# A change to a kernel

A Trainium2 kernel in raw Bass. Each change is traced through the code before it is run; then its result is given, and at the end why.

## The inputs

From the reference program:

~~~python
D_MODEL = 1024
BATCH = 1
SEQ = 1024
DEPTH = 1
DEC_BATCH = 8
DEC_SEQ = 8
PAST_LEN = 256
PAGE_SIZE = 128
HEAD_DIM = 64
N_HEADS = D_MODEL // HEAD_DIM
H_A = (3 * N_HEADS) // 8
G_B = N_HEADS // 4
H_C = N_HEADS - H_A - G_B
W_A = H_A * HEAD_DIM
W_B = G_B * HEAD_DIM
W_C = H_C * HEAD_DIM
MIX_WIDTH = W_A + W_B + W_C
GDN_CONV = 4
GDN_CHUNK = 64
CHUNK = 128
FOX_QBLOCK = 128
D_FF = 2816
FFN_CONV = 3
N_IN = 4 * W_A + 2 * H_A + 2 * W_B + 3 * W_C + H_C
EPS = 1e-6
NEG_INF = -1e30
kernel_name = 'hymba_gdn_gmlp_fox_convffn_step'
~~~

## The kernel

This version passes the check below. Parts that the changes do not touch are left out, as marked.

~~~python
from contextlib import ExitStack
import concourse.bass as bass
import numpy as np
from concourse import mybir
F32 = mybir.dt.float32
BF16 = mybir.dt.bfloat16
F32R = mybir.dt.float32r
I32 = mybir.dt.int32
ACT = mybir.ActivationFunctionType
ALU = mybir.AluOpType
AX = mybir.AxisListType
P = 128
D = 1024
KD = D // P
SEQ = 1024
NT = SEQ // P
NBATCH = 8
SSEQ = 8
NSAMP = NBATCH * SSEQ
TOK = SEQ + NSAMP
HD = 64
H_A, G_B, H_C = 6, 4, 6
W_A, W_B, W_C = H_A * HD, G_B * HD, H_C * HD
PAIRS = H_A // 2
PAGE = 128
NPAGE = 2
NPOOL = 20
PAST = NPAGE * PAGE
# ... lines 29 to 35 left out
FT_C = 2 * W_C // P
FT = FT_A + FT_C + 1
TM_COLS = W_A + 2 * W_B + W_C
THIRD = 364
COLS = tuple((c, min(THIRD, TOK - c)) for c in range(0, TOK, THIRD))
REST = SEQ - 2 * THIRD
TM_PARTS = ((W_A, 2 * W_B), (0, W_A), (W_A + 2 * W_B, W_C))
NEG = -1e30
C_ID = 0
C_MASK = C_ID + P
C_TRI = C_MASK + P
C_TRI8 = C_TRI + P
# ... lines 48 to 56 stand in the diff
C_END = C_SEL9 + NSEQ
D_SEL = 0
D_LVL = D_SEL + 2 * H_A * P
D_BD = D_LVL + 2 * P
D_MASK = D_BD + P
D_MASK8 = D_MASK + 2 * P
D_END = D_MASK8 + 2 * NSAMP
def constants():
    c = np.zeros((P, C_END), np.float32)
    c[:, C_MASK:C_MASK + P] = np.where(np.arange(P)[None, :] <= np.arange(P)[:, None], 0.0, NEG)
    i, j = np.arange(P)[:, None], np.arange(P)[None, :]
    c[:, C_ID:C_ID + P] = i == j
    c[:, C_TRI:C_TRI + P] = j >= i
    c[:, C_TRI8:C_TRI8 + NSAMP] = ((j >= i) & (j // SSEQ == i // SSEQ))[:, :NSAMP]
    for q in range(4):
        for h in range(H_A):
            o = C_PAIR + (h // 2) * P + (h % 2) * HD
            c[32 * q + h, o:o + HD] = 1
            c[32 * q + h, C_ROW48 + h * SSEQ:C_ROW48 + (h + 1) * SSEQ] = 1
# ... lines 76 to 87 stand in the diff
        c[t, C_BLK + t // SSEQ] = 1
    c[0:HD, C_HALF] = c[HD:P, C_HALF + 1] = 1
    for h in range(H_A):
        for n, terms in enumerate(COMBINED):
            for r, w in terms:
# ... lines 93 to 125 left out
class Chain:
    def __init__(self, eng, sem, base=0):
        self.eng, self.sem, self.base, self.n = eng, sem, base, 0
    def link(self, ins, K=None):
        self.n += 1
        ins.then_inc(self.sem, 1)
        if K:
            wait_apart(self.eng, K, (self.sem, self.base + self.n))
        else:
            self.eng.wait_ge(self.sem, self.base + self.n)
def wait_apart(eng, K, *waits):
    waits = [(sem, n if isinstance(n, int) else eng.snap(eng.to_reg(n))) for sem, n in waits]
    eng.wait_ge(K.cst_in, 32)
    for sem, n in waits:
        eng.wait_ge(sem, n)
def after(eng, sem, n):
    if not (isinstance(n, int) and n <= 0):
        eng.wait_ge(sem, n)
def stage_semaphores(nc, own):
    taken = []
    def clear():
        nc.clear_and_free_semaphores(taken)
        nc.all_engine_barrier()
    own.callback(clear)
    def sem(name, ahead=0):
        taken.append(nc.alloc_semaphore(name=name))
        if ahead:
            nc.sync.sem_inc(taken[-1], ahead)
        return taken[-1]
    return sem
# ... lines 156 to 177 left out
def token_projection(nc, ctx, K):
    with ExitStack() as own:
        sem = stage_semaphores(nc, own)
        sb = lambda n, s, d=F32: own.enter_context(nc.sbuf_tensor(n, s, d))
# ... lines 182 to 184 left out
        FIRST = 4
# ... lines 186 to 208 left out
        st = sb("tp_st", [P, 6])
# ... lines 210 to 230 left out
        block = own.enter_context(nc.Block())
# ... lines 232 to 236 left out
        def _(sp):
# ... lines 238 to 252 left out
            def v_store(t):
                sp.wait_ge(z_out, 2 * NTT + t + 1)
                sp.dma_start(K.v_out[cols(t)], vs[0:ROWS[t], t % 2]).then_inc(v_out[t % 2], 16)
                sp.dma_start(K.scr_v[cols(t)], vs[0:ROWS[t], t % 2]).then_inc(v_out[t % 2], 16)
# ... lines 257 to 259 left out
            sp.dma_start(K.cst[:], K.cst_d).then_inc(K.cst_in, 16)
# ... lines 261 to 266 left out
            for dst, src in ((gn[:], K.gn_d.broadcast_to([P, HD])), (lng[:], K.lng_d.broadcast_to([P, W_B])),
                             (lnb[:], K.lnb_d.broadcast_to([P, W_B])), (wsT[:], K.wsT_d), (wsT8[:], K.wsT8_d),
                             (bs[:], K.bs_d)):
                sp.dma_start(dst, src).then_inc(small_in, 16)
# ... lines 271 to 311 left out
        def _(pool):
# ... lines 313 to 318 left out
            def norm(t):
# ... lines 320 to 330 left out
            def lo(t):
# ... lines 332 to 339 left out
            def split(r):
                s, i = r // 4, r % 4
                n = TM_PARTS[s][1]
                pool.wait_ge(whi_set, r + 1)
                pool.tensor_tensor(weights(s)[:, 1, 2 * i:2 * i + 2], raw[:, r % 2, :, 0:n], weights(s)[:, 0, 2 * i:2 * i + 2],
                                   ALU.subtract).then_inc(wlo_p, 1)
# ... lines 346 to 454 left out
            def split(r):
                s, i = r // 4, r % 4
                n = TM_PARTS[s][1]
                act.wait_ge(raw_in[r % 2], 16 * (r // 2 + 1))
                if s == 2:
                    act.wait_ge(z_mm, NTT)
                act.activation(weights(s)[:, 0, 2 * i:2 * i + 2], raw[:, r % 2, :, 0:n], ACT.Copy).then_inc(whi_set, 1)
# ... lines 462 to 497 left out
        def _(dve):
# ... lines 499 to 508 left out
            def split(r):
                s, i = r // 4, r % 4
                n = TM_PARTS[s][1]
                dve.wait_ge(whi_set, r + 1)
                dve.tensor_tensor(weights(s)[:, 1, 2 * i:2 * i + 2], raw[:, r % 2, :, 0:n], weights(s)[:, 0, 2 * i:2 * i + 2],
                                  ALU.subtract).then_inc(wlo_d, 1)
# ... lines 515 to 522 left out
            def h(t):
# ... lines 524 to 528 left out
                else:
                    chain = Chain(dve, h_chain)
                    for n, (o, a, b, op) in enumerate(made):
                        ins = dve.tensor_tensor(o, a, b, op)
# ... lines 533 to 584 left out
def feature_projection(nc, ctx, K):
    with ExitStack() as own:
        sem = stage_semaphores(nc, own)
        sb = lambda n, s, d=F32: own.enter_context(nc.sbuf_tensor(n, s, d))
# ... lines 589 to 602 left out
        bias = sb("fp_bias", [P, 2])
# ... lines 604 to 608 left out
        ps = [own.enter_context(nc.psum_tensor(f"fp_ps{i}", [P, 3, 512], F32)) for i in range(2)]
# ... lines 610 to 625 left out
        block = own.enter_context(nc.Block())
        @block.sync
        def _(sp):
# ... lines 629 to 665 left out
        def _(pe):
            def norm(a, p):
# ... lines 668 to 717 left out
        def _(pool):
# ... lines 719 to 724 left out
            def split(i):
                pool.wait_ge(w_hi_set, i + 1)
                after(pool, fm_mm, i - 1)
                pool.tensor_tensor(w_lo[:, i % 2], wf[:, i % 2], w_hi[:, i % 2], ALU.subtract).then_inc(w_lo_set, 1)
# ... lines 729 to 741 left out
        def _(act):
            act.wait_ge(zero_set, 3)
            def split(i):
                act.wait_ge(w_in[i % 2], 16 * (i // 2 + 1))
                after(act, fm_mm, i - 1)
                act.activation(w_hi[:, i % 2], wf[:, i % 2], ACT.Copy).then_inc(w_hi_set, 1)
# ... lines 748 to 750 left out
            def evict(i):
# ... lines 752 to 757 left out
                act.activation(zs[:, k, :, TAPS_A - 1:], ps[1 - k][:, 2, REST:REST + NSAMP].rearrange("p (b s) -> p b s", s=SSEQ),
                               ACT.Copy).then_inc(fm_out, 1)
# ... lines 760 to 770 left out
            chain = Chain(act, row_act)
# ... lines 772 to 779 left out
            act.sem_inc(fm_out, 1)
# ... lines 781 to 792 left out
            for c in range(FT_C):
# ... lines 794 to 801 left out
                act.activation(K.qkc[:, c, SEQ:TOK], ps[i % 2][:, 2, REST:REST + NSAMP], ACT.Copy, scale=scale).then_inc(fm_out, 1)
# ... lines 803 to 807 left out
            act.activation(K.gl[:], psR[:, 0:PAIRS * 16].rearrange("p (j n) -> p j n", j=PAIRS), ACT.Exp).then_inc(fin, 1)
        @block.vector
        def _(dve):
            dve.wait_ge(small_in, 80)
            def conv(i):
                k = i % 2
                chain = Chain(dve, conv_chain, i * 6)
# ... lines 815 to 819 left out
                for tap in range(TAPS_A):
                    w = cw[:, i, tap:tap + 1]
                    a, b = zp[:, k, tap:tap + SEQ], zs[:, k, :, tap:tap + SSEQ]
                    if tap == 0:
                        one = dve.tensor_scalar(yp, a, w, None, ALU.mult)
                        two = dve.tensor_scalar(ys, b, w, None, ALU.mult)
                    else:
                        one = dve.scalar_tensor_tensor(yp, a, w, yp, ALU.mult, ALU.add)
                        two = dve.scalar_tensor_tensor(ys, b, w, ys, ALU.mult, ALU.add)
                    if tap < TAPS_A - 1:
                        one.then_inc(conv_chain, 1)
# ... lines 831 to 833 left out
            def norm(a):
# ... lines 835 to 839 left out
            chain = Chain(dve, row_dve)
# ... lines 841 to 868 left out
def forgetting_attention(nc, ctx, K):
    with ExitStack() as own:
        sem = stage_semaphores(nc, own)
        sb = lambda n, s, d=F32: own.enter_context(nc.sbuf_tensor(n, s, d))
        UNITS = PAIRS * NT
        QC = 2 * P
        nb = sb("fa_nb", [P, 2, 2, SEQ])
        pb = sb("fa_p", [P, 2, 2, SEQ])
        pt = sb("fa_pt", [P, 2, 2, NT, QC])
        st = sb("fa_st", [P, 2, 2, 4])
        dg = sb("fa_dg", [P, 2, 2, P])
        c16 = sb("fa_c16", [P, 2 * P], BF16)
        psS = [own.enter_context(nc.psum_tensor(f"fa_psS{i}", [P, SEQ], F32)) for i in range(2)]
        psT = [own.enter_context(nc.psum_tensor(f"fa_psT{i}", [P, 4, P], F32)) for i in range(2)]
        psO = [own.enter_context(nc.psum_tensor(f"fa_psO{i}", [P, 512], F32)) for i in range(2)]
# ... lines 884 to 890 stand in the diff
                for b in range(0, u % NT + 1, 4):
                    groups.append((u, hh, b, min(4, u % NT + 1 - b)))
        group_of = {g[:3]: n for n, g in enumerate(groups)}
        on_dve = [n % 2 == 1 for n in range(len(groups))]
        done_act = [sum(not d for d in on_dve[:n + 1]) for n in range(len(groups))]
        done_dve = [sum(on_dve[:n + 1]) for n in range(len(groups))]
        block = own.enter_context(nc.Block())
# ... lines 898 to 902 left out
        def spread(eng, n):
# ... lines 904 to 908 left out
            dst, src = pt[:, hh, q % 2, b:b + size, (i % 2) * P:(i % 2 + 1) * P], psT[n % 2][:, 0:size, :]
            if on_dve[n]:
                eng.tensor_copy(dst, src).then_inc(pt_dve, 1)
            else:
                eng.activation(dst, src, ACT.Copy).then_inc(pt_act, 1)
        def output(eng, q, hh):
            j, m = q // (NT // 2), q % (NT // 2)
            at = rows_of[hh], 5 + j, slice(m * QC, (m + 1) * QC)
            src = psO[hh][rows_of[hh], 0:QC]
            if eng is nc.scalar:
                eng.wait_ge(pv_mm, 2 * q + hh + 1)
                eng.activation(K.h_hi[at], src, ACT.Copy).then_inc(o_act, 1)
            else:
                eng.wait_ge(o_act, 2 * q + hh + 1)
                eng.tensor_tensor(K.h_lo[at], src, K.h_hi[at], ALU.subtract).then_inc(o_dve, 1)
        def mine(u, dve):
# ... lines 925 to 935 stand in the diff
                j, i = u // NT, u % NT
                n = (i + 1) * P
                after(pe, max_set, 2 * u)
                for c in range(0, n, 512):
                    w = min(512, n - c)
                    for hh in range(2):
                        r = rows_of[hh]
                        pe.matmul(psS[hh][:, c:c + w], K.qkc[r, j, i * P:(i + 1) * P], K.qkc[r, PAIRS + j, c:c + w],
                                  start=True, stop=(c + w < n))
                for hh in range(2):
                    pe.matmul(psS[hh][:, i * P:n], c16[:, 0:P], c16[:, P:2 * P], start=False, stop=True).then_inc(s_mm, 1)
# ... lines 947 to 957 left out
            def values(q):
# ... lines 959 to 964 left out
                for b in range(2 * m + 2):
                    c = P if b == 2 * m + 1 else 0
                    for hh in range(2):
                        last = pe.matmul(psO[hh][rows_of[hh], c:QC], K.vx[:, b, (2 * j + hh) * HD:(2 * j + hh + 1) * HD], pt[:, hh, q % 2, b, c:QC],
# ... lines 969 to 975 stand in the diff
                if 1 <= u <= UNITS:
# ... lines 977 to 982 stand in the diff
                n = (u % NT + 1) * P
# ... lines 984 to 1006 stand in the diff
                n = (i + 1) * P
                if i == 0:
                    dve.wait_ge(nb_in[j % 2], 32 * (j // 2 + 1))
                dve.wait_ge(s_mm, 2 * u + hh + 1)
                if u >= 2:
                    dve.wait_ge(t_mm, group_of[u - 2, hh, i_last(u - 2)] + 1)
                chain.link(dve.tensor_tensor_reduce(pb[:, u % 2, hh, 0:n], psS[hh][:, 0:n], nb[:, j % 2, hh, 0:n], 1.0, -3e38,
                                                    ALU.add, ALU.max, st[:, u % 2, hh, 0:1]))
                dve.tensor_scalar(st[:, u % 2, hh, 1:2], st[:, u % 2, hh, 0:1], -1.0, None, ALU.mult).then_inc(max_set, 1)
            def i_last(u):
                return (u % NT) // 4 * 4
            def scale(u, hh):
# ... lines 1019 to 1028 stand in the diff
                if u < UNITS:
                    scale(u, 0)
                    scale(u, 1)
# ... lines 1032 to 1199 stand in the diff
        sb = lambda n, s, d=F32: own.enter_context(nc.sbuf_tensor(n, s, d))
        H, G3, NP, NG = H_A, 3, NT + 1, (NT + 2) // 2
        SEQ_OF = [NT] + list(range(NT))
        SIZE = [NSAMP] + [P] * NT
        START = [t * P for t in SEQ_OF]
# ... lines 1205 to 1219 left out
        T = sb("dr_T", [P, 2, H, P])
# ... lines 1221 to 1223 left out
        R = sb("dr_R", [P, H, HD])
# ... lines 1225 to 1236 left out
        Q = {(0, 0): bank[0], (1, 0): bank[1], (0, 1): bank[2], (1, 1): bank[3]}
        bank_k, bank_v = bank[4], bank[5]
        A, B = bank[0:2], bank[2:4]
        C = bank[4:8]
# ... lines 1241 to 1254 left out
        block = own.enter_context(nc.Block())
# ... lines 1256 to 1259 left out
        def substitute(eng, g):
            nb = H * blocks(GROUP[g][0]) * len(GROUP[g])
            k = g % 2
            chain = Chain(eng, sub_chain, 30 * g)
# ... lines 1264 to 1277 left out
        def _(sp):
            sp.dma_start(dc[:], K.dcst_d).then_inc(dc_in, 16)
            def load(i):
                n, c0 = SIZE[i], START[i]
                after(sp, g_mm, 4 * (i - 2))
                sp.dma_start(stg[:, i % 3, :, 0:n], K.scr_qkv[:, :, c0:c0 + n]).then_inc(g_in[i % 3], 16)
# ... lines 1284 to 1303 left out
            def spread(g):
                sp.wait_ge(t_out[g], 32)
                for i in GROUP[g]:
                    n, nb = SIZE[i], blocks(i)
                    for w in range(2):
                        src = K.scr_T[w, i, 0:H * nb].rearrange("(h b) (r c) -> h b r c", h=H, r=16)
                        sp.dma_start(td[0:n, i, w], src.rearrange("h b r c -> (b r) h c")).then_inc(td_in[g], 16)
# ... lines 1311 to 1364 left out
        def _(pool):
# ... lines 1366 to 1373 left out
            def expand(i, w):
                n, nb = SIZE[i], blocks(i)
                dst = (T, TT)[w][0:n, i % 2, :, 0:n].rearrange("p h (b c) -> p h b c", c=16)
                src = td[0:n, i, w].unsqueeze(2).broadcast_to([n, H, nb, 16])
# ... lines 1378 to 1396 left out
            def norm(i):
                n = SIZE[i]
                pool.wait_ge(red_set, i + 1)
                pool.tensor_scalar(ss[0:n, 1], ss[0:n, 0], 1.0 / HD, EPS, ALU.mult, ALU.add).then_inc(rn_chain, 1)
# ... lines 1401 to 1418 left out
            for i in range(NP):
                if i:
                    pool.wait_ge(s_set, i)
                    pool.tensor_tensor(S2[:], S[:], K.gl[:, :, i - 1:i].broadcast_to([P, PAIRS, HD]), ALU.mult).then_inc(s2_set, 1)
# ... lines 1423 to 1432 left out
        def _(pe):
# ... lines 1434 to 1441 left out
            def decays(i):
                n, c0 = SIZE[i], START[i]
                mask = mk16 if n == P else mk8
                for b, (e, x, nh) in enumerate(BANK):
                    after(pe, la_set, 4 * (i - 1) + b + 1)
                    ps = Q[e, x]
                    pe.matmul(ps[0:n, 0:2 * nh * n], id16[0:n, 0:n], mask[:, 0:2 * nh, :], start=True, stop=False)
                    for y in range(nh):
                        h = 4 * x + 2 * y + e
                        for a in range(2):
                            c = (2 * y + a) * n
                            o = D_SEL + (2 * h + a) * P
                            last = pe.matmul(ps[0:n, c:c + n], dc[:, o:o + n], K.rows[:, c0:c0 + n], start=False,
                                             stop=(y == nh - 1 and a == 1))
                    last.then_inc(e_mm, 1)
# ... lines 1457 to 1827 left out
def output_projection(nc, ctx, K):
    with ExitStack() as own:
        sem = stage_semaphores(nc, own)
        sb = lambda n, s, d=F32: own.enter_context(nc.sbuf_tensor(n, s, d))
# ... lines 1832 to 1844 left out
        psO = [own.enter_context(nc.psum_tensor(f"op_psO{i}", [P, D], F32)) for i in range(2)]
# ... lines 1846 to 1851 left out
        block = own.enter_context(nc.Block())
# ... lines 1853 to 1855 left out
        def _(sp):
            for kk in range(KD):
                after(sp, wlo_set, kk - 1)
                sp.dma_start(raw[:, kk % 2], K.w_out_d[:, kk]).then_inc(raw_in[kk % 2], 16)
                if kk == 1:
                    for t in range(2):
                        sp.dma_start(xt[:, t], K.x[cols(t)]).then_inc(x_in[t], 16)
                if kk == 3:
                    sp.dma_start(gp[:], K.gpost_d[0:1].broadcast_to([P, D])).then_inc(g_in, 16)
                    sp.dma_start(gg[:, 0], K.scr[0:1, 2 * D:3 * D].broadcast_to([P, D])).then_inc(g_in, 16)
                    for b in range(NBATCH):
                        sp.dma_start(gg[b * SSEQ:(b + 1) * SSEQ, 1], K.scr[b + 1:b + 2, 2 * D:3 * D].broadcast_to([SSEQ, D]))\
                            .then_inc(g_in, 16)
            for t in range(2, NTT):
                sp.wait_ge(x1_set, t - 1)
                sp.dma_start(xt[0:ROWS[t], t % 2], K.x[cols(t)]).then_inc(x_in[t % 2], 16)
# ... lines 1872 to 1942 left out
        def _(dve):
# ... lines 1944 to 1960 left out
            def h2(t):
# ... lines 1962 to 1966 left out
                else:
                    chain = Chain(dve, h2_chain)
                    for n, (o, a, b, op) in enumerate(made):
                        ins = dve.tensor_tensor(o, a, b, op)
# ... lines 1971 to 1978 left out
def ffn_up(nc, ctx, K, yT):
    with ExitStack() as own:
        sem = stage_semaphores(nc, own)
        sb = lambda n, s, d=F32: own.enter_context(nc.sbuf_tensor(n, s, d))
# ... lines 1983 to 1993 left out
        ps = [own.enter_context(nc.psum_tensor(f"fu_ps{i}", [P, 3, 512], F32)) for i in range(2)]
# ... lines 1995 to 1998 left out
        block = own.enter_context(nc.Block())
# ... lines 2000 to 2006 left out
        def _(sp):
            for k in range(RING):
                sp.dma_start(wu[:, k], K.w_up_d[k]).then_inc(w_in[k], 16)
            sp.dma_start(prev[:], K.fprev_d).then_inc(small_in, 16)
            sp.dma_start(cw[:], K.fconv_d).then_inc(small_in, 16)
            with sp.Fori(1, NTILE // RING) as i:
                for k in range(RING):
                    sp.wait_ge(w_lo_set, RING * (i - 1) + k + 1)
                    sp.dma_start(wu[:, k], K.w_up_d[bass.ds(RING * i + k, 1)].rearrange("a p k n -> (a p) k n"))\
                        .then_inc(w_in[k], 16)
            sp.wait_ge(copied, 2 * NTILE + 1)
            sp.dma_start(K.p_fconv, pst[:]).then_inc(st_out, 16)
            sp.dma_start(K.s_fconv, prev[:]).then_inc(st_out, 16)
            sp.wait_ge(st_out, 32)
        @block.tensor
        def _(pe):
            def tile(i, slot):
                pe.wait_ge(w_hi_set, i + 1)
                after(pe, out, i - 1)
                for kk in range(KD):
                    for h in (K.h_hi, K.h_lo):
                        for n, (c, size) in enumerate(COLS):
                            pe.matmul(ps[slot][:, n, 0:size], w_hi[:, slot, kk, :], h[:, kk, c:c + size],
                                      start=(kk == 0 and h is K.h_hi), stop=False)
                pe.wait_ge(w_lo_set, i + 1)
                for kk in range(KD):
                    for n, (c, size) in enumerate(COLS):
                        last = pe.matmul(ps[slot][:, n, 0:size], w_lo[:, slot, kk, :], K.h_hi[:, kk, c:c + size],
                                         start=False, stop=(kk == KD - 1))
                last.then_inc(mm, 1)
            pairs(pe, tile)
# ... lines 2038 to 2041 left out
            def split(i, k):
                pool.wait_ge(w_hi_set, i + 1)
                after(pool, mm, i - 1)
                pool.tensor_tensor(w_lo[:, k], wu[:, k], w_hi[:, k], ALU.subtract).then_inc(w_lo_set, 1)
# ... lines 2046 to 2065 left out
        def _(act):
            act.wait_ge(zero_set, 2)
            def split(i, k):
                act.wait_ge(w_in[k], 8 * (i - k) + 16)
                after(act, mm, i - 1)
                act.activation(w_hi[:, k], wu[:, k], ACT.Copy).then_inc(w_hi_set, 1)
# ... lines 2072 to 2095 left out
        def _(dve):
            dve.wait_ge(small_in, 32)
            def conv(j, k):
                i = 2 * j + k
                chain = Chain(dve, chain_s, i * 4)
# ... lines 2101 to 2105 left out
                for tap in range(TAPS_F):
                    w = flat(cw[:, bass.ds(i, 1), tap:tap + 1])
                    a, b = zp[:, k, tap:tap + SEQ], zs[:, k, :, tap:tap + SSEQ]
                    if tap == 0:
                        one = dve.tensor_scalar(yp, a, w, None, ALU.mult)
                        two = dve.tensor_scalar(ys, b, w, None, ALU.mult)
                    else:
                        one = dve.scalar_tensor_tensor(yp, a, w, yp, ALU.mult, ALU.add)
                        two = dve.scalar_tensor_tensor(ys, b, w, ys, ALU.mult, ALU.add)
                    if tap < TAPS_F - 1:
                        one.then_inc(chain_s, 1)
# ... lines 2117 to 2129 left out
def ffn_down(nc, ctx, K, yT):
    with ExitStack() as own:
        sem = stage_semaphores(nc, own)
        sb = lambda n, s, d=F32: own.enter_context(nc.sbuf_tensor(n, s, d))
        RING = 2
        NPASS, TP = 3, 3
# ... lines 2136 to 2148 left out
        ps = [own.enter_context(nc.psum_tensor(f"fd_ps{i}", [P, D], F32)) for i in range(TP)]
# ... lines 2150 to 2153 left out
        block = own.enter_context(nc.Block())
# ... lines 2155 to 2158 left out
        def _(sp):
            def load(f, k, g):
                after(sp, lo_set, g - RING + 1)
                sp.dma_start(wd[:, k], K.w_down_d[bass.ds(f, 1)].rearrange("a p n -> (a p) n")).then_inc(w_in[k], 16)
            load(0, 0, 0)
            load(1, 1, 1)
            sp.dma_start(gp[:], K.gpost_d[1:2].broadcast_to([P, D])).then_inc(g_in, 16)
            sp.dma_start(gg[:, 0], K.scr[0:1, 5 * D:6 * D].broadcast_to([P, D])).then_inc(g_in, 16)
# ... lines 2167 to 2196 left out
        def _(pool):
            pool.memset(mhalf[:], -0.5).then_inc(half_set, 1)
            pool.wait_ge(half_set, 1)
            def part(f, k, g, p):
                w = width(p)[0]
                after(pool, mm, g - 1)
                pool.tensor_copy(y_hi[:, k, 0:w], flat(yT[:, bass.ds(f, 1), p * W:p * W + w])).then_inc(y_hi_set, 1)
            def finish(p, n, rows):
                t, k = TP * p + n, n
                pool.wait_ge(sq_set, t + 1)
                pool.tensor_scalar(ss[0:rows, k, 1:2], ss[0:rows, k, 0:1], 1.0 / D, EPS, ALU.mult, ALU.add)\
                    .then_inc(r_chain, 1)
                pool.wait_ge(r_chain, t + 1)
                pool.tensor_tensor(ss[0:rows, k, 2:3], ss[0:rows, k, 1:2], mhalf[0:rows], ALU.pow).then_inc(r_set, 1)
            slices(pool, part, finish)
        @block.tensor
        def _(pe):
# ... lines 2214 to 2238 left out
        def _(act):
            def part(f, k, g, p):
                act.wait_ge(w_in[k], 8 * (g - k) + 16)
                after(act, mm, g - 1)
                act.activation(w_hi[:, k], wd[:, k], ACT.Copy).then_inc(w_hi_set, 1)
# ... lines 2244 to 2260 left out
        def _(dve):
            def part(f, k, g, p):
# ... lines 2263 to 2267 left out
                dve.tensor_tensor(w_lo[:, k], wd[:, k], w_hi[:, k], ALU.subtract).then_inc(lo_set, 1)
# ... lines 2269 to 2279 left out
            def late(p):
                dve.wait_ge(out_chain, TP * (p + 1))
                dve.wait_ge(x_in, 16 * TP * (p + 1))
                for n, rows in enumerate(width(p)[1]):
                    dve.tensor_tensor(yo[0:rows, n], yo[0:rows, n], x1[0:rows, n], ALU.add).then_inc(out_set, 1)
            slices(dve, part, finish, late)
def build(nc, A, O):
    K = Kernel()
    with ExitStack() as ctx:
        sb = lambda stack, n, s, d=F32, side="left": stack.enter_context(nc.sbuf_tensor(n, s, d, side=side))
        sem = lambda n: ctx.enter_context(nc.semaphore(n))
        K.x, K.cT, K.w_ada, K.b_ada, K.cst_d, K.gpre_d = A["x"], A["cT"], A["w_ada"], A["b_ada"], A["cst"], A["gpre"]
        K.dcst_d = A["dcst"]
        K.w_tm_d, K.gn_d, K.lng_d, K.lnb_d, K.wsT_d, K.wsT8_d, K.bs_d = (A[n] for n in "w_tm gn lng lnb wsT wsT8 bs".split())
        K.w_fm_d, K.gprev_d, K.gconv_d, K.bias_d, K.reset_d = (A[n] for n in "w_fm gprev gconv bias reset".split())
        K.page_table, K.ckT, K.cv, K.clf, K.s0_d = (A[n] for n in "page_table ckT cv clf s0".split())
        K.w_out_d, K.gpost_d, K.w_up_d, K.fprev_d, K.fconv_d, K.w_down_d = (
            A[n] for n in "w_out gpost w_up fprev fconv w_down".split())
        K.y, K.v_out, K.chunk_v, K.p_gconv, K.s_gconv, K.k_out, K.logf_out, K.p_S, K.s_S, K.p_fconv, K.s_fconv = (
            O[n] for n in "y v chunk_v p_gconv s_gconv k logf p_S s_S p_fconv s_fconv".split())
        K.scr = nc.dram_tensor("scr_mod", (NSEQ, 6 * D), F32).ap()
        K.scr_x = nc.dram_tensor("scr_x1", (TOK, D), F32).ap()
        K.scr_tok = nc.dram_tensor("scr_tok", (TOK, W_A + W_B), F32).ap()
        K.scr_qkv = nc.dram_tensor("scr_qkv", (P, FT_A, TOK), F32).ap()
        scr_la = nc.dram_tensor("scr_la", (NT + 1, 2, H_A * (P * P + P)), F32).ap()
        K.la_at = lambda i, n, a: head_squares(scr_la[i, a], n)
        K.la_blocks = lambda i, n: diagonal_blocks(scr_la[i, 1], n)
        K.scr_T = nc.dram_tensor("scr_T", (2, NT + 1, 8 * H_A, 256), F32).ap()
        K.scr_v = nc.dram_tensor("scr_v", (TOK, W_C), F32).ap()
        K.scr_nd = nc.dram_tensor("scr_nd", (H_C, SEQ), F32).ap()
        K.cst_in = sem("cst_in")
        with ExitStack() as mixer, ExitStack() as up:
            K.h_hi, K.h_lo = (sb(up, n, [P, KD, TOK], F32R) for n in ("h_hi", "h_lo"))
            K.cst = sb(mixer, "cst", [P, C_END], side="right")
# ... lines 2314 to 2316 left out
            K.ident, K.tri = K.cst[:, C_ID:C_ID + P], K.cst[:, C_TRI:C_TRI + P]
            K.tri8 = K.cst[0:NSAMP, C_TRI8:C_TRI8 + NSAMP]
            token_projection(nc, ctx, K)
            with ExitStack() as mix:
                K.rows = sb(mix, "rows", [P, TOK])
                K.tm = sb(mix, "tm", [P, NT + 1, 5 * H_A])
                K.ec = sb(mix, "ec", [P, NT + 1, 3 * H_A])
                K.gl = sb(mix, "gl", [P, PAIRS, 16])
# ... lines 2325 to 2334 stand in the diff
            with ExitStack() as ffn:
                yT = sb(ffn, "yT", [P, KF, TOK], side="right")
                ffn_up(nc, ctx, K, yT)
                up.close()
                ffn_down(nc, ctx, K, yT)
# ... lines 2340 to 2342 left out
def diagonal_blocks(ap, n):
    step = 16 * n + 16
    rows = ap[0:H_A * (n // 16) * step].rearrange("(q x) -> q x", x=step)[:, 0:16 * n]
# ... lines 2346 to 2351 left out
def kernel(**inputs):
# ... lines 2353 to 2362 left out
    bias = np.zeros((P, 2), np.float32)
# ... lines 2364 to 2371 left out
    before = lambda s: np.ascontiguousarray(s.reshape(*s.shape[:2], -1, P).transpose(3, 2, 0, 1))
    arrays = {
# ... lines 2374 to 2383 left out
        "wsT8": np.tile(ws[:, :SSEQ, :SSEQ].transpose(2, 0, 1), (NBATCH, 1, NBATCH)),
# ... lines 2385 to 2407 left out
    rows = lambda v: v.transpose(2, 1, 0).reshape(1, 1, v.shape[2], -1)
# ... lines 2409 to 2412 left out
    lf = r["logf"].T
    c = lambda v: np.ascontiguousarray(v)
    pg, smp = (1, 1, NT, P), (1, NBATCH, SSEQ)
# ... lines 2416 to 2424 left out
~~~

## The check

Each version is built for the chip and then run in the instruction-level simulator with its race detector on. The run must end, and the outputs must be finite and agree with the reference within bounds. A version can fail by a data race, a semaphore race, a deadlock, NaN or inf, wrong values, a read of memory that it has not written, or a refusal by the build. The simulator fills memory that was never written with NaN and refuses most reads of bytes that still belong to an earlier tile.

## Change 1, to the kernel above

~~~diff
--- before.py
+++ after.py
@@ -48,9 +48,7 @@
 C_PAIR = C_TRI8 + NSAMP
 C_ROW48 = C_PAIR + PAIRS * P
 C_CAUS = C_ROW48 + H_C * SSEQ
-C_OWN = C_CAUS + NBATCH * NSAMP
-C_PICK = C_OWN + W_C
-C_BLK = C_PICK + SSEQ
+C_BLK = C_CAUS + SSEQ
 C_HALF = C_BLK + NBATCH
 C_COMB = C_HALF + 2
 C_SEL9 = C_COMB + 5 * H_A
@@ -76,12 +74,8 @@
     for h in range(H_C):
         for q in range(SSEQ):
             r = h * SSEQ + q
-            caus = np.full((NBATCH, NBATCH, SSEQ), NEG, np.float32)
-            for b in range(NBATCH):
-                caus[b, b, :q + 1] = 0
-            c[r, C_CAUS:C_CAUS + NBATCH * NSAMP] = caus.reshape(-1)
-            c[r, C_OWN + h * HD:C_OWN + (h + 1) * HD] = 1
-            c[r, C_PICK + q] = 1
+            c[r, C_CAUS:C_CAUS + SSEQ] = NEG
+            c[r, C_CAUS:C_CAUS + q + 1] = 0
     for n in range(NSEQ):
         c[n::32, C_SEL9 + n] = 1
     for t in range(NSAMP):
@@ -884,7 +878,27 @@
         c16_set, s_mm, at_chain, max_set, p_set, t_mm, pt_act, pt_dve, pv_mm, dg_set, o_act, o_dve = (
             sem("fa_" + n) for n in "c16_set s_mm at_chain max_set p_set t_mm pt_act pt_dve pv_mm dg_set o_act o_dve".split())
         nb_in = [sem("fa_nb_in0"), sem("fa_nb_in1")]
+        R = H_C * SSEQ
+        KEYS = PAST + SSEQ
+        table = sb("ca_table", [1, NBATCH * NPAGE], I32)
+        kp = sb("ca_k", [P, 2, PAIRS, PAST])
+        vp = sb("ca_v", [P, 2, NPAGE, W_C])
+        vo = sb("ca_vo", [SSEQ, 2, W_C])
+        dn = sb("ca_dn", [R, 2, KEYS])
+        qb = sb("ca_q", [P, 2, PAIRS, R])
+        pc = sb("ca_p", [R, KEYS])
+        ptc = sb("ca_pt", [P, NPAGE + 1, R])
+        stc = sb("ca_st", [R, 4])
+        dgc = sb("ca_dg", [R, R])
+        own48 = sb("ca_own48", [R, NBATCH, SSEQ])
+        (table_in, ca_clear, ca_q, own_mm, own_set, ca_dn, ca_s, ca_max, ca_p, ca_dg, ca_t, ca_pt, ca_v, ca_hi, ca_lo) = (
+            sem("ca_" + n) for n in "table_in clear q own_mm own_set dn s max p dg t pt v hi lo".split())
+        page_in = [sem("ca_page_in0"), sem("ca_page_in1")]
+        LOADS = 16 * (3 * NPAGE + 1)
+        FIRST = 2
+        OUT = 512 - PAIRS * NSAMP
         rows_of = [slice(0, HD), slice(HD, P)]
+        free = [(psO[1], rows_of[0]), (psO[0], rows_of[1])]
         groups = []
         for u in range(UNITS):
             for hh in range(2):
@@ -925,11 +939,40 @@
             return [n for n, g in enumerate(groups) if g[0] == u and on_dve[n] == dve]
         @block.sync
         def _(sp):
-            for j in range(PAIRS):
+            def decays(j):
                 for hh in range(2):
-                    if j >= 2:
-                        sp.wait_ge(max_set, 2 * NT * (j - 1))
+                    after(sp, max_set, 2 * NT * (j - 1))
                     sp.dma_start(nb[:, j % 2, hh], K.scr_nd[2 * j + hh:2 * j + hh + 1].broadcast_to([P, SEQ])).then_inc(nb_in[j % 2], 16)
+            def pages(b):
+                k, t = b % 2, SEQ + b * SSEQ
+                after(sp, ca_v, b - 1)
+                for pg in range(NPAGE):
+                    v = sp.value_load(table[0:1, b * NPAGE + pg:b * NPAGE + pg + 1], min_val=0, max_val=NPOOL - 1)
+                    rows = slice(pg * PAGE, (pg + 1) * PAGE)
+                    sp.dma_start(kp[:, k, :, rows], K.ckT[bass.ds(v, 1)].rearrange("a p j n -> (a p) j n")).then_inc(page_in[k], 16)
+                    sp.dma_start(vp[:, k, pg, :], K.cv[bass.ds(v, 1)].rearrange("a p n -> (a p) n")).then_inc(page_in[k], 16)
+                    src = K.clf[bass.ds(v, 1)].rearrange("a p n -> (a p) n").unsqueeze(1).broadcast_to([H_C, SSEQ, PAGE])
+                    sp.dma_start(dn[:, k, rows], src).then_inc(page_in[k], 16)
+                sp.dma_start(vo[:, k], K.scr_v[t:t + SSEQ]).then_inc(page_in[k], 16)
+            sp.dma_start(table[:], K.page_table).then_inc(table_in, 16)
+            decays(0)
+            sp.wait_ge(table_in, 16)
+            pages(0)
+            decays(1)
+            for b in range(1, NBATCH):
+                pages(b)
+                if b == 3:
+                    decays(2)
+        @block.gpsimd
+        def _(pool):
+            pool.memset(qb[:], 0.0).then_inc(ca_clear, 1)
+            pool.wait_ge(ca_clear, 1)
+            for b in range(NBATCH):
+                t = SEQ + b * SSEQ
+                after(pool, ca_s, b - 1)
+                for h in range(H_C):
+                    r = rows_of[h % 2]
+                    pool.tensor_copy(qb[r, b % 2, h // 2, h * SSEQ:(h + 1) * SSEQ], K.qkc[r, h // 2, t:t + SSEQ]).then_inc(ca_q, 1)
         @block.tensor
         def _(pe):
             def scores(u):
@@ -969,7 +1012,39 @@
                                          start=(b == 0), stop=(b == 2 * m + 1))
                         if b == 2 * m + 1:
                             last.then_inc(pv_mm, 1)
+            def scores_c(b):
+                pe.wait_ge(page_in[b % 2], LOADS * (b // 2 + 1))
+                pe.wait_ge(ca_q, H_C * (b + 1))
+                if b == 0:
+                    pe.wait_ge(own_set, 1)
+                ps = psO[1][0:R]
+                for w, c in ((PAST, 0), (SSEQ, PAST)):
+                    for j in range(PAIRS):
+                        k = kp[:, b % 2, j, :] if c == 0 else K.qkc[:, PAIRS + j, SEQ + b * SSEQ:SEQ + (b + 1) * SSEQ]
+                        last = pe.matmul(ps[:, c:c + w], qb[:, b % 2, j, :], k, start=(j == 0), stop=(j == PAIRS - 1))
+                last.then_inc(ca_s, 1)
+            def turn_c(b):
+                pe.wait_ge(ca_dg, b + 1)
+                for c in range(2 * NPAGE):
+                    ps, rows = free[c % 2]
+                    pe.matmul(ps[rows, c // 2 * R:(c // 2 + 1) * R], pc[:, c * HD:(c + 1) * HD], dgc[:], start=True, stop=True)
+                pe.matmul(psO[1][0:SSEQ, NPAGE * R:(NPAGE + 1) * R], pc[:, PAST:KEYS], dgc[:], start=True, stop=True).then_inc(ca_t, 1)
+            def values_c(b):
+                pe.wait_ge(ca_pt, 3 * (b + 1))
+                for j in range(PAIRS):
+                    for c in range(NPAGE + 1):
+                        for e in range(2):
+                            h = 2 * j + e
+                            ps, rows = free[e]
+                            n = P if c < NPAGE else SSEQ
+                            v = (vp[:, b % 2, c] if c < NPAGE else vo[:, b % 2])[:, h * HD:(h + 1) * HD]
+                            o = OUT + j * NSAMP + b * SSEQ
+                            last = pe.matmul(ps[rows, o:o + SSEQ], v, ptc[0:n, c, h * SSEQ:(h + 1) * SSEQ],
+                                             start=(c == 0), stop=(c == NPAGE))
+                last.then_inc(ca_v, 1)
             pe.wait_ge(c16_set, 1)
+            pe.matmul(psO[1][0:R, 0:NSAMP], K.cst[64:64 + H_C, C_ROW48:C_ROW48 + R], K.rows[64:64 + H_C, SEQ:TOK], start=True, stop=True)\
+                .then_inc(own_mm, 1)
             for u in range(UNITS + 2):
                 if u < UNITS:
                     scores(u)
@@ -977,6 +1052,9 @@
                     turn(u - 1)
                 if u >= 3 and u % 2 == 1:
                     values((u - 3) // 2)
+                b, step = divmod(u - FIRST, 3)
+                if 0 <= b < NBATCH:
+                    (scores_c, turn_c, values_c)[step](b)
         @block.scalar
         def _(act):
             def exp(u, hh):
@@ -984,23 +1062,39 @@
                 act.wait_ge(max_set, 2 * u + hh + 1)
                 p = pb[:, u % 2, hh, 0:n]
                 act.activation(p, p, ACT.Exp, bias=st[:, u % 2, hh, 1:2], accum_out=st[:, u % 2, hh, 2:3]).then_inc(p_set, 1)
-            for u in range(UNITS + 1):
-                before = mine(u - 1, False) if u else []
+            def exp_c(b):
+                act.wait_ge(ca_max, b + 1)
+                act.activation(pc[:], pc[:], ACT.Exp, bias=stc[:, 1:2], accum_out=stc[:, 2:3]).then_inc(ca_p, 1)
+            def spread_c(b):
+                act.wait_ge(ca_t, b + 1)
+                after(act, ca_v, b)
+                for ps, rows in free:
+                    act.activation(ptc[rows, 0:NPAGE], ps[rows, 0:NPAGE * R].rearrange("p (c r) -> p c r", c=NPAGE), ACT.Copy)\
+                        .then_inc(ca_pt, 1)
+                act.activation(ptc[0:SSEQ, NPAGE], psO[1][0:SSEQ, NPAGE * R:(NPAGE + 1) * R], ACT.Copy).then_inc(ca_pt, 1)
+            for u in range(UNITS + 2):
+                before = mine(u - 1, False) if 0 < u <= UNITS else []
                 half = len(before) // 2
                 for hh in range(2):
                     if u < UNITS:
                         exp(u, hh)
                     for n in (before[:half], before[half:])[hh]:
                         spread(act, n)
+                if (u - FIRST) % 3 == 2 and 0 <= (u - FIRST) // 3 < NBATCH:
+                    spread_c((u - FIRST) // 3)
                 if u >= 3 and u % 2 == 1:
                     output(act, (u - 3) // 2, 0)
                     output(act, (u - 3) // 2, 1)
-            output(act, UNITS // 2 - 1, 0)
-            output(act, UNITS // 2 - 1, 1)
+                b, step = divmod(u - FIRST, 3)
+                if step == 0 and 0 <= b < NBATCH:
+                    exp_c(b)
+            act.wait_ge(ca_v, NBATCH)
+            for ps, rows in free:
+                act.activation(K.h_hi[rows, 5:8, SEQ:TOK], ps[rows, OUT:512].rearrange("p (j t) -> p j t", j=PAIRS), ACT.Copy)\
+                    .then_inc(ca_hi, 1)
         @block.vector
         def _(dve):
             dve.tensor_copy(c16[:], K.cst[:, C_ID:C_ID + 2 * P]).then_inc(c16_set, 1)
-            dve.tensor_copy(K.nd[:], K.rows[64:64 + H_C, SEQ:TOK])
             chain = Chain(dve, at_chain)
             def maximum(u, hh):
                 j, i = u // NT, u % NT
@@ -1019,10 +1113,32 @@
                 dve.wait_ge(p_set, 2 * u + hh + 1)
                 chain.link(dve.reciprocal(st[:, u % 2, hh, 3:4], st[:, u % 2, hh, 2:3]))
                 dve.tensor_scalar(dg[:, u % 2, hh, :], K.ident, st[:, u % 2, hh, 3:4], None, ALU.mult).then_inc(dg_set, 1)
+            def decay_c(b):
+                dve.wait_ge(page_in[b % 2], LOADS * (b // 2 + 1))
+                chain.link(dve.tensor_tensor_scan(dn[:, b % 2, 0:PAST], one, dn[:, b % 2, 0:PAST], 0.0, ALU.mult, ALU.subtract))
+                dve.tensor_scalar(dn[:, b % 2, PAST:KEYS], own48[:, b], dn[:, b % 2, PAST - 1:PAST], None, ALU.add).then_inc(ca_dn, 1)
+            def maximum_c(b):
+                dve.wait_ge(ca_dn, b + 1)
+                dve.wait_ge(ca_s, b + 1)
+                after(dve, ca_t, b)
+                chain.link(dve.tensor_tensor_reduce(pc[:], psO[1][0:R, 0:KEYS], dn[:, b % 2], 1.0, -3e38, ALU.add, ALU.max, stc[:, 0:1]))
+                dve.tensor_scalar(stc[:, 1:2], stc[:, 0:1], -1.0, None, ALU.mult).then_inc(ca_max, 1)
+            def scale_c(b):
+                dve.wait_ge(ca_p, b + 1)
+                chain.link(dve.reciprocal(stc[:, 3:4], stc[:, 2:3]))
+                dve.tensor_scalar(dgc[:], K.ident[0:R, 0:R], stc[:, 3:4], None, ALU.mult).then_inc(ca_dg, 1)
+            caus = K.cst[0:R, C_CAUS:C_CAUS + SSEQ].unsqueeze(1).broadcast_to([R, NBATCH, SSEQ])
+            dve.wait_ge(own_mm, 1)
+            chain.link(dve.tensor_tensor(own48[:], psO[1][0:R, 0:NSAMP].rearrange("p (b s) -> p b s", s=SSEQ), caus, ALU.add))
+            dve.sem_inc(own_set, 1)
+            one = K.cst[0:R, C_TRI + P - 1:C_TRI + P].broadcast_to([R, PAST])
             for u in range(UNITS + 2):
+                b, step = divmod(u - FIRST, 3)
                 if u < UNITS:
                     maximum(u, 0)
                     maximum(u, 1)
+                if step == 1 and 0 <= b < NBATCH:
+                    scale_c(b)
                 if 1 <= u <= UNITS:
                     for n in mine(u - 1, True):
                         spread(dve, n)
@@ -1032,168 +1148,16 @@
                 if u >= 3 and u % 2 == 1:
                     output(dve, (u - 3) // 2, 0)
                     output(dve, (u - 3) // 2, 1)
-def cached_attention(nc, ctx, K):
-    with ExitStack() as own:
-        sem = stage_semaphores(nc, own)
-        sb = lambda n, s, d=F32: own.enter_context(nc.sbuf_tensor(n, s, d))
-        R = H_C * SSEQ
-        KEYS = PAST + NSAMP
-        table = sb("ca_table", [1, NBATCH * NPAGE], I32)
-        kp = sb("ca_k", [P, 2, PAIRS, PAST])
-        vp = sb("ca_v", [P, 2, NPAGE, W_C])
-        lf = sb("ca_lf", [H_C, 2, PAST])
-        one = sb("ca_one", [H_C, PAST])
-        dn = sb("ca_dn", [H_C, 2, KEYS])
-        qb = sb("ca_q", [P, 2, PAIRS, R])
-        mk = sb("ca_mk", [R, 2, KEYS])
-        pb = sb("ca_p", [R, 2, KEYS])
-        pt = sb("ca_pt", [P, 2, 3, R])
-        om = sb("ca_om", [R, 2, W_C])
-        st = sb("ca_st", [R, 2, 4])
-        psS = [own.enter_context(nc.psum_tensor(f"ca_psS{i}", [P, 512], F32)) for i in range(2)]
-        psT = [own.enter_context(nc.psum_tensor(f"ca_psT{i}", [P, 512], F32)) for i in range(2)]
-        psV = [own.enter_context(nc.psum_tensor(f"ca_psV{i}", [P, 512], F32)) for i in range(2)]
-        psO = [own.enter_context(nc.psum_tensor(f"ca_psO{i}", [P, 512], F32)) for i in range(2)]
-        table_in, halves = sem("table_in"), sem("halves")
-        page_in = [sem("page_in0"), sem("page_in1")]
-        clear, clear_d, q_set, d_set, ca_exp, ca_norm, ca_chain, ca_hi = (
-            sem("ca_" + n) for n in "clear clear_d q_set d_set exp norm chain hi".split())
-        ca_s, ca_p, ca_t, ca_pt, ca_v, ca_om, ca_o, ca_out = (
-            sem("ca_" + n, 1) for n in "s p t pt v om o out".split())
-        block = own.enter_context(nc.Block())
-        @block.sync
-        def _(sp):
-            sp.dma_start(table[:], K.page_table).then_inc(table_in, 16)
-            sp.wait_ge(table_in, 16)
-            def load(b, k):
-                after(sp, ca_v, b)
-                for pg in range(NPAGE):
-                    v = sp.value_load(table[0:1, bass.ds(b * NPAGE + pg, 1)], min_val=0, max_val=NPOOL - 1)
-                    rows = slice(pg * PAGE, (pg + 1) * PAGE)
-                    sp.dma_start(kp[:, k, :, rows], K.ckT[bass.ds(v, 1)].rearrange("a p j n -> (a p) j n")).then_inc(page_in[k], 16)
-                    sp.dma_start(vp[:, k, pg, :], K.cv[bass.ds(v, 1)].rearrange("a p n -> (a p) n")).then_inc(page_in[k], 16)
-                    sp.dma_start(lf[:, k, rows], K.clf[bass.ds(v, 1)].rearrange("a p n -> (a p) n")).then_inc(page_in[k], 16)
-            load(0, 0)
-            load(1, 1)
-            with sp.Fori(1, NBATCH // 2) as i:
-                for k in range(2):
-                    load(2 * i + k, k)
-        LOADS = 3 * NPAGE * 16
-        @block.gpsimd
-        def _(pool):
-            pool.memset(qb[:], 0.0)
-            pool.memset(mk[:], 0.0).then_inc(clear, 1)
-            pool.wait_ge(clear, 1)
-            def stage(b, k):
-                after(pool, ca_s, b)
-                after(pool, ca_p, b)
-                for e in range(2):
-                    r = slice(e * HD, (e + 1) * HD)
-                    for j in range(PAIRS):
-                        h = 2 * j + e
-                        last = pool.tensor_copy(qb[r, k, j, h * SSEQ:(h + 1) * SSEQ],
-                                                K.qkc[r, j, bass.ds(b * SSEQ + SEQ, SSEQ)])
-                    last.then_inc(halves, 1)
-                    pool.wait_ge(halves, 2 * b + e + 1)
-                pool.tensor_copy(mk[:, k, PAST:KEYS], K.cst[0:R, bass.ds(b * NSAMP + C_CAUS, NSAMP)]).then_inc(q_set, 1)
-            stage(0, 0)
-            stage(1, 1)
-            with pool.Fori(1, NBATCH // 2) as i:
-                for k in range(2):
-                    stage(2 * i + k, k)
-        @block.tensor
-        def _(pe):
-            with pe.Fori(0, NBATCH // 2) as i:
-                for k in range(2):
-                    b = 2 * i + k
-                    pe.wait_ge(page_in[k], LOADS * i + LOADS)
-                    pe.wait_ge(q_set, b + 1)
-                    pe.wait_ge(d_set, b + 1)
-                    pe.wait_ge(ca_p, 2 * i + 1)
-                    s = psS[k][0:R, 0:KEYS]
-                    pe.matmul(s, K.cst[0:H_C, C_ROW48:C_ROW48 + R], dn[:, k, :], start=True, stop=False)
-                    for j in range(PAIRS):
-                        pe.matmul(s[:, 0:PAST], qb[:, k, j, :], kp[:, k, j, :], start=False, stop=False)
-                        last = pe.matmul(s[:, PAST:KEYS], qb[:, k, j, :], K.qkc[:, PAIRS + j, SEQ:TOK], start=False,
-                                         stop=(j == PAIRS - 1))
-                    last.then_inc(ca_s, 1)
-                for k in range(2):
-                    b = 2 * i + k
-                    wait_apart(pe, K, (ca_norm, b + 1), (ca_pt, 2 * i + 1))
-                    for c in range(3):
-                        n = P if c < NPAGE else NSAMP
-                        last = pe.transpose(psT[k][0:n, c * R:(c + 1) * R], pb[:, k, c * P:c * P + n], K.ident[0:R, 0:R])
-                    last.then_inc(ca_t, 1)
-                for k in range(2):
-                    b = 2 * i + k
-                    pe.wait_ge(ca_pt, b + 2)
-                    pe.wait_ge(ca_om, 2 * i + 1)
-                    for c in range(NPAGE):
-                        pe.matmul(psV[k][0:R, 0:W_C], pt[:, k, c, :], vp[:, k, c, :], start=(c == 0), stop=False)
-                    pe.matmul(psV[k][0:R, 0:W_C], pt[0:NSAMP, k, NPAGE, :], K.vx[0:NSAMP, NT], start=False, stop=True)\
-                        .then_inc(ca_v, 1)
-                for k in range(2):
-                    b = 2 * i + k
-                    pe.wait_ge(ca_om, b + 2)
-                    pe.wait_ge(ca_out, 2 * i + 1)
-                    for j in range(PAIRS):
-                        last = pe.matmul(psO[k][:, j * SSEQ:(j + 1) * SSEQ], om[:, k, j * P:(j + 1) * P],
-                                         K.cst[0:R, C_PICK:C_PICK + SSEQ], start=True, stop=True)
-                    last.then_inc(ca_o, 1)
-        @block.scalar
-        def _(act):
-            with act.Fori(0, NBATCH // 2) as i:
-                for k in range(2):
-                    b = 2 * i + k
-                    act.wait_ge(ca_p, b + 2)
-                    act.activation(pb[:, k], pb[:, k], ACT.Exp, bias=st[:, k, 1:2], accum_out=st[:, k, 2:3]).then_inc(ca_exp, 1)
-                for k in range(2):
-                    b = 2 * i + k
-                    act.wait_ge(ca_t, b + 2)
-                    act.wait_ge(ca_v, 2 * i + 1)
-                    act.activation(pt[:, k, 0:NPAGE, :], psT[k][:, 0:NPAGE * R].rearrange("p (c r) -> p c r", c=NPAGE), ACT.Copy)
-                    act.activation(pt[0:NSAMP, k, NPAGE, :], psT[k][0:NSAMP, NPAGE * R:3 * R], ACT.Copy).then_inc(ca_pt, 1)
-                for k in range(2):
-                    b = 2 * i + k
-                    act.wait_ge(ca_o, b + 2)
-                    act.activation(K.h_hi[:, 5:8, bass.ds(b * SSEQ + SEQ, SSEQ)],
-                                   psO[k][:, 0:PAIRS * SSEQ].rearrange("p (j s) -> p j s", j=PAIRS), ACT.Copy)\
-                        .then_inc(ca_hi, 1)
-        @block.vector
-        def _(dve):
-            dve.memset(one[:], 1.0).then_inc(clear_d, 1)
-            dve.wait_ge(clear_d, 1)
-            with dve.Fori(0, NBATCH // 2) as i:
-                chain = Chain(dve, ca_chain, i * 6)
-                for k in range(2):
-                    b = 2 * i + k
-                    dve.wait_ge(page_in[k], LOADS * i + LOADS)
-                    dve.wait_ge(ca_s, 2 * i + 1)
-                    chain.link(dve.tensor_tensor_scan(dn[:, k, 0:PAST], one[:], lf[:, k], 0.0, ALU.mult, ALU.subtract))
-                    dve.tensor_scalar(dn[:, k, PAST:KEYS], K.nd[:], dn[:, k, PAST - 1:PAST], None, ALU.add)\
-                        .then_inc(d_set, 1)
-                for k in range(2):
-                    b = 2 * i + k
-                    wait_apart(dve, K, (ca_s, b + 2), (q_set, b + 1), (ca_t, 2 * i + 1))
-                    chain.link(dve.tensor_tensor_reduce(pb[:, k], psS[k][0:R, 0:KEYS], mk[:, k], 1.0, -3e38, ALU.add, ALU.max,
-                                                        st[:, k, 0:1]))
-                    dve.tensor_scalar(st[:, k, 1:2], st[:, k, 0:1], -1.0, None, ALU.mult).then_inc(ca_p, 1)
-                for k in range(2):
-                    b = 2 * i + k
-                    dve.wait_ge(ca_exp, b + 1)
-                    chain.link(dve.reciprocal(st[:, k, 3:4], st[:, k, 2:3]))
-                    dve.tensor_scalar(pb[:, k], pb[:, k], st[:, k, 3:4], None, ALU.mult).then_inc(ca_norm, 1)
-                for k in range(2):
-                    b = 2 * i + k
-                    dve.wait_ge(ca_v, b + 2)
-                    dve.wait_ge(ca_o, 2 * i + 1)
-                    dve.tensor_tensor(om[:, k], psV[k][0:R, 0:W_C], K.cst[0:R, C_OWN:C_OWN + W_C], ALU.mult).then_inc(ca_om, 1)
-                for k in range(2):
-                    b = 2 * i + k
-                    dve.wait_ge(ca_hi, b + 1)
-                    dve.tensor_tensor(K.h_lo[:, 5:8, bass.ds(b * SSEQ + SEQ, SSEQ)],
-                                      psO[k][:, 0:PAIRS * SSEQ].rearrange("p (j s) -> p j s", j=PAIRS),
-                                      K.h_hi[:, 5:8, bass.ds(b * SSEQ + SEQ, SSEQ)], ALU.subtract).then_inc(ca_out, 1)
+                if step == 0 and 0 <= b < NBATCH:
+                    if b == 0:
+                        decay_c(0)
+                    maximum_c(b)
+                if step == 2 and 0 <= b < NBATCH - 1:
+                    decay_c(b + 1)
+            for e, (ps, rows) in enumerate(free):
+                dve.wait_ge(ca_hi, e + 1)
+                dve.tensor_tensor(K.h_lo[rows, 5:8, SEQ:TOK], ps[rows, OUT:512].rearrange("p (j t) -> p j t", j=PAIRS),
+                                  K.h_hi[rows, 5:8, SEQ:TOK], ALU.subtract).then_inc(ca_lo, 1)
 def delta_rule(nc, ctx, K):
     with ExitStack() as own:
         sem = stage_semaphores(nc, own)
@@ -2325,10 +2289,8 @@
                 with ExitStack() as group_c:
                     K.vx = sb(group_c, "vx", [P, NT + 1, W_C])
                     K.qkc = sb(group_c, "qkc", [P, FT_C, TOK])
-                    K.nd = sb(group_c, "nd", [H_C, NSAMP])
                     feature_projection(nc, ctx, K)
                     forgetting_attention(nc, ctx, K)
-                    cached_attention(nc, ctx, K)
                 delta_rule(nc, ctx, K)
             output_projection(nc, ctx, K)
             mixer.close()
~~~

### Trace

1. Hunks in order.
 - Constants: `C_OWN` and `C_PICK` go, and `C_CAUS` shrinks to 8 columns.
 - `constants()`: the causal rows shrink to match.
 - Attention allocations: 11 `ca_*` SBUF tensors, 17 semaphores, `free` halves of `psO`.
 - SP: `decays`, `pages`. Pool: `qb`.
 - PE: own-decay matmul, `scores_c`, `turn_c`, `values_c`.
 - ACT: `exp_c`, `spread_c`, final copy. DVE: `decay_c`, `maximum_c`, `scale_c`, final subtract.
 - `cached_attention`, its call and `K.nd` are removed.

2. Constants. Offsets are 0, 128, 256, 384, 448, 832 (`C_ROW48`), 880 (`C_CAUS`), 888, 896, 898, 928, with the end at 937 if NSEQ is 9. Row r = 8h+q gets NEG over 8 columns, then zeros over 0..q, so key s is open for s <= q. `C_ROW48` is filled at rows 32q'+h, so rows 64..69 hold the head selectors that the new matmul takes. `C_TRI + P - 1` is j = 127, where j >= i on every row, so `one` is all ones.

3. Own decays. `pe.matmul(psO[1][0:R, 0:NSAMP], K.cst[64:64 + H_C, ...], K.rows[64:64 + H_C, SEQ:TOK]` has K = 6 on both sides from partition 64, and output [48,64]. These are the rows formerly copied into `K.nd`. DVE waits `own_mm` 1, links, then does `sem_inc(own_set, 1)` after the chain wait. PE needs `own_set` before `scores_c(0)` overwrites the columns. PE's earlier wait is `c16_set`, which DVE gives first, so there is no cycle.

4. Page loads. One b makes 2*3+1 = 7 DMAs, 112 = LOADS. b=0 and b=2 share `page_in[0]`, waited at 112 and 224. Can b=2's increments meet b=0's wait? `after(sp, ca_v, b - 1)` holds b=2 until `ca_v` is 1. `values_c(0)` follows `ca_pt`, `ca_t`, `ca_dg`, `ca_p`, `ca_max`, `ca_dn`, so both PE and DVE have passed 112. The same wait frees `kp`, `vp`, `vo` and `dn` slot 0. b=7 waits `ca_v` 6 and fills slot 1, last used by b=5.

5. The `dn` load has destination [48,128] and source `broadcast_to([H_C, SSEQ, PAGE])`. Both have 6144 elements, and row 8h+q receives head h. Only the source repeats elements, which the Trainium skill's DMA page allows. Whether the builder takes unequal ranks is not printed; the destination's partitions are still dim 0.

6. Decay arithmetic. The scan computes 1*state - lf in place over 256 columns, linked; then `dn[..., PAST:KEYS]` = own48 + column 255. DMA writes only 0:256 and DVE fills 256:264, so all 264 are written before `maximum_c`. The former bias through the `C_ROW48` matmul now arrives as an addition of the same quantity.

7. Pool. `ca_clear` orders the memset before the copies. Six increments per b answer PE's `H_C * (b + 1)`. Could b=1's copies stand in for b=0's, since even heads use cores 0-3 and odd heads cores 4-7? The GPSIMD page says completion needs all eight cores, idle ones sending a dummy, and each core takes instructions in sequence. A later completion therefore implies the earlier ones. b=2 waits `ca_s` 1, when slot 0 has been read. Here each copy has its own increment.

8. PSUM sharing. Main `values` writes psO[0] rows 0:64 and psO[1] rows 64:128, columns 0:256. The new work uses the opposite rows. The PSUM page makes collision and zero region a matter of bank x 32-partition quadrant, so the two uses are apart; M=48 rounds to 64 and stays inside.
 Within the free rows:
 - scores take columns 0:264, turned probabilities 0:144, outputs 320:512.
 - `turn_c(b)` waits `ca_dg`, hence after the DVE read in `maximum_c(b)`.
 - `values_c(b)` waits `ca_pt` 3(b+1), hence after ACT's reads.
 - `scores_c(b+1)` follows in PE order.
 Starts clear bits over old output columns, but those groups have stopped and their data stays. Groups for e=0 and e=1 interleave in different banks.

9. Shapes. `turn_c`: c=0 gives keys 0:64 on rows 0:64, c=1 keys 64:128 on rows 64:128, both in chunk 0; c=2,3 go to chunk 1 at column 48. The last matmul gives 8 keys at 96:144. `ptc[keys, c, r]` thus matches `vp[:, slot, c]` and `vo`. b=7, j=2 writes 320+128+56 = 504:512, inside the bank. The final copy reads 192 columns as 3x64 into chunks 5:8.

10. Own values. `vo` comes from `K.scr_v[t:t + SSEQ]`, which `v_store` writes in an earlier stage; its final completion wait is in left-out lines.

11. Single-buffered `pc`, `dgc`, `stc`, `ptc`. `maximum_c(1)` waits `ca_t` 1, so `turn_c(0)` has read `pc` and `dgc`. ACT's read of `stc[:,1:2]` is behind the `ca_p` that `scale_c(0)` awaited. `spread_c(1)` waits `ca_v` 1 before rewriting `ptc`. DVE read-after-write pairs use `chain.link`.

12. Deadlock.
 - u=2: PE runs `scores_c(0)`, DVE `decay_c(0)` and `maximum_c(0)`, ACT ends with `exp_c(0)`.
 - u=3: DVE runs `maximum(3)`, then `scale_c(0)`; PE reaches `turn_c(0)` after `turn(2)` and `values(0)`.
 - u=4: ACT spreads unit 3, whose `turn(3)` precedes `values_c(0)`, then runs `spread_c(0)`. DVE runs `decay_c(1)`, whose pages have no `ca_v` wait.
 - u=13, a middle trip: 11 = 3*3+2, so `values_c(3)`, `spread_c(3)` and `decay_c(4)`; pages(4) needs `ca_v` 3, given at u=10.
 - u=23, 24, 25 carry b=7. ACT's range now reaches 25, so `spread_c(7)` and output 11 exist, once each.
 - SP issues `decays(2)` after pages(3), which needs `ca_v` 2 from u=7; it then waits `max_set` 16, also u=7, well before u=16.

13. Tail. ACT waits `ca_v` 8; PE has finished these rows. DVE waits `ca_hi` e+1, so each quadrant has one reader at a time.

14. Space, in bytes. The stage's old tensors: 16384+16384+32768+64*... needs care: `st` is 2*2*4*4 = 64, not more. So 16384+16384+32768+64+2048+512 = 68160. New: 64+6144+6144+3072+2112+1152+1056+576+16+192+256 = 20784. Held: 69632+3748+4352+1080+648+192+13824+26112 = 119588. Total 208532 against about 208 KiB, roughly 212992, leaving roughly 4460. Lines 2314-2316 are left out and could hold more, so this closes only for printed tensors. PSUM is 4+2+2 = 8 banks, unchanged.

15. Legality. Pool touches SBUF only; DVE has one PSUM input per instruction; two-SBUF-input operations start at the same partition. Sixteen unrolled `value_load` calls on SP replace eight; the register budget is not shown.

16. Weighing. No printed line fails. Remaining risks are build refusals (tight SBUF, mixed-rank `dn` DMA, registers), then a detector stricter on Pool or shared banks. The riskiest new access is PE's rewriting of psO[1] rows 0:64 between DVE and ACT reads, closed by `pe.wait_ge(ca_dg, b + 1)` and `pe.wait_ge(ca_pt, 3 * (b + 1))`. The forecast is a pass.

Verdict before the run: it passes the check (chance of passing: 77 in 100).

### Result

The version passed the check. It also gave the right result on a Trainium2 chip.

## Why change 1 passed

A near version was refused by the build:

~~~text
AssertionError: ran out of SBUF while allocating tensor ca_q (dt.float32[128, 3, 8, 48]); need 4608B, have 3200B (base=221152, top=224352)
  line 2368, in kernel: build(nc, A, O)
  line 2294, in build: forgetting_attention(nc, ctx, K)
  line 890, in forgetting_attention: qb = sb("ca_q", [P, PAIRS, NBATCH, R])
  line 866, in <lambda>: sb = lambda n, s, d=F32: own.enter_context(nc.sbuf_tensor(n, s, d))
~~~

From that version to this one:

~~~diff
--- before.py
+++ after.py
@@ -885,8 +885,6 @@
         vp = sb("ca_v", [P, 2, NPAGE, W_C])
         vo = sb("ca_vo", [SSEQ, 2, W_C])
-        lf = sb("ca_lf", [R, 2, PAST])
-        one = sb("ca_one", [R, PAST])
         dn = sb("ca_dn", [R, 2, KEYS])
-        qb = sb("ca_q", [P, PAIRS, NBATCH, R])
+        qb = sb("ca_q", [P, 2, PAIRS, R])
         pc = sb("ca_p", [R, KEYS])
         ptc = sb("ca_pt", [P, NPAGE + 1, R])
@@ -955,5 +953,5 @@
                     sp.dma_start(vp[:, k, pg, :], K.cv[bass.ds(v, 1)].rearrange("a p n -> (a p) n")).then_inc(page_in[k], 16)
                     src = K.clf[bass.ds(v, 1)].rearrange("a p n -> (a p) n").unsqueeze(1).broadcast_to([H_C, SSEQ, PAGE])
-                    sp.dma_start(lf[:, k, rows], src).then_inc(page_in[k], 16)
+                    sp.dma_start(dn[:, k, rows], src).then_inc(page_in[k], 16)
                 sp.dma_start(vo[:, k], K.scr_v[t:t + SSEQ]).then_inc(page_in[k], 16)
             sp.dma_start(table[:], K.page_table).then_inc(table_in, 16)
@@ -968,11 +966,12 @@
         @block.gpsimd
         def _(pool):
-            pool.memset(one[:], 1.0).then_inc(ca_clear, 1)
             pool.memset(qb[:], 0.0).then_inc(ca_clear, 1)
-            pool.wait_ge(ca_clear, 2)
-            for h in range(H_C):
-                a = rows_of[h % 2], h // 2
-                pool.tensor_copy(qb[a][:, :, h * SSEQ:(h + 1) * SSEQ],
-                                 K.qkc[a][:, SEQ:TOK].rearrange("p (b s) -> p b s", s=SSEQ)).then_inc(ca_q, 1)
+            pool.wait_ge(ca_clear, 1)
+            for b in range(NBATCH):
+                t = SEQ + b * SSEQ
+                after(pool, ca_s, b - 1)
+                for h in range(H_C):
+                    r = rows_of[h % 2]
+                    pool.tensor_copy(qb[r, b % 2, h // 2, h * SSEQ:(h + 1) * SSEQ], K.qkc[r, h // 2, t:t + SSEQ]).then_inc(ca_q, 1)
         @block.tensor
         def _(pe):
@@ -1016,12 +1015,12 @@
             def scores_c(b):
                 pe.wait_ge(page_in[b % 2], LOADS * (b // 2 + 1))
+                pe.wait_ge(ca_q, H_C * (b + 1))
                 if b == 0:
                     pe.wait_ge(own_set, 1)
-                    pe.wait_ge(ca_q, H_C)
                 ps = psO[1][0:R]
                 for w, c in ((PAST, 0), (SSEQ, PAST)):
                     for j in range(PAIRS):
                         k = kp[:, b % 2, j, :] if c == 0 else K.qkc[:, PAIRS + j, SEQ + b * SSEQ:SEQ + (b + 1) * SSEQ]
-                        last = pe.matmul(ps[:, c:c + w], qb[:, j, b, :], k, start=(j == 0), stop=(j == PAIRS - 1))
+                        last = pe.matmul(ps[:, c:c + w], qb[:, b % 2, j, :], k, start=(j == 0), stop=(j == PAIRS - 1))
                 last.then_inc(ca_s, 1)
             def turn_c(b):
@@ -1117,5 +1116,5 @@
             def decay_c(b):
                 dve.wait_ge(page_in[b % 2], LOADS * (b // 2 + 1))
-                chain.link(dve.tensor_tensor_scan(dn[:, b % 2, 0:PAST], one[:], lf[:, b % 2], 0.0, ALU.mult, ALU.subtract))
+                chain.link(dve.tensor_tensor_scan(dn[:, b % 2, 0:PAST], one, dn[:, b % 2, 0:PAST], 0.0, ALU.mult, ALU.subtract))
                 dve.tensor_scalar(dn[:, b % 2, PAST:KEYS], own48[:, b], dn[:, b % 2, PAST - 1:PAST], None, ALU.add).then_inc(ca_dn, 1)
             def maximum_c(b):
@@ -1133,5 +1132,5 @@
             chain.link(dve.tensor_tensor(own48[:], psO[1][0:R, 0:NSAMP].rearrange("p (b s) -> p b s", s=SSEQ), caus, ALU.add))
             dve.sem_inc(own_set, 1)
-            dve.wait_ge(ca_clear, 1)
+            one = K.cst[0:R, C_TRI + P - 1:C_TRI + P].broadcast_to([R, PAST])
             for u in range(UNITS + 2):
                 b, step = divmod(u - FIRST, 3)
~~~

The tightest place is SBUF space. The near version stopped at `ca_q`: "need 4608B, have 3200B". It kept `lf` (2048 bytes per partition) and `one` (1024) below that tensor, and `qb` held all eight samples.

This version drops `lf` and `one`, so 3200 becomes 6272. The declaration `qb = sb("ca_q", [P, 2, PAIRS, R])` takes 1152. `pc`, `ptc`, `stc`, `dgc` and `own48` take 2096 more by their shapes, leaving about 3 KB. Both cuts are needed. Shrinking `qb` alone leaves 2048 for those 2096, and dropping only `lf` and `one` leaves 1664. Neither variant was run. The limit comes from the message.

The saved bytes need new order, which the code gives. Two `qb` slots are guarded by `after(pool, ca_s, b - 1)` before a rewrite and `pe.wait_ge(ca_q, H_C * (b + 1))` before a read. The in-place scan on `dn` follows `dve.wait_ge(page_in[b % 2], LOADS * (b // 2 + 1))`. A slot is reloaded only after `after(sp, ca_v, b - 1)`. `one` is now column 127 of the triangle, which is 1 on every row.

In PSUM the new work uses the halves of `psO` that the main values leave free, and the skill's PSUM page sets collisions by bank and quadrant.

The trace in hindsight. The forecast was right. Steps 4, 7, 8 and 11 close the ordering and PSUM reuse. Step 14 found the tight resource. Its printed sum, 208532, recounts correctly. The message implies about 3 KB free rather than its 4460, the rest lying in what the printed sum omits, such as lines 2314 to 2316.

Step 7 is false in "odd heads cores 4-7". Cores count from the operand's start partition, so a 64-row operand starting at 64 also uses cores 0 to 3. Its conclusion on `ca_q` survives.

Step 10 rested on left-out completion waits of `v_store`, step 5 left the mixed-rank DMA open, and step 15 left the registers open. The build accepted the DMA and the registers, and the run settles the step 10 doubt for the simulator and that chip run.

To carry over. When a stage is merged into another so that both sets of buffers are live together, add up per-partition bytes for every tensor still to be allocated. Then check each buffer shrunk to two slots for a wait before its rewrite and one before its read.
